# A change to a kernel

A Trainium2 kernel in raw Bass. Each change is traced through the code before it is run; then its result is given, and at the end why.

## The inputs

From the reference program:

~~~python
D_MODEL = 1024
BATCH = 1
SEQ = 512
DEPTH = 2
HEAD_DIM = 64
A_HEADS = 8
A_KV_HEADS = 2
B_HEADS = 8
B_KV_HEADS = 2
IDX_HEADS = 8
IDX_DIM = 64
WINDOW = 128
BLOCK = 128
TOPK_MAX = 256
ROPE_THETA = 10000.0
D_FF = ((-(-8 * D_MODEL // 3)) + 255) // 256 * 256
ALPHA = (2.0 * DEPTH) ** 0.25
BETA = (8.0 * DEPTH) ** -0.25
A_Q = A_HEADS * HEAD_DIM
A_KV = A_KV_HEADS * HEAD_DIM
B_Q = B_HEADS * HEAD_DIM
B_KV = B_KV_HEADS * HEAD_DIM
I_Q = IDX_HEADS * IDX_DIM
I_K = IDX_DIM
I_W = IDX_HEADS
_PIECES = [A_Q, A_KV, A_KV, B_Q, B_KV, B_KV, I_Q, I_K]
SPLITS = [int(v) for v in np.cumsum(_PIECES)]
D_IN = SPLITS[-1] + I_W
kernel_name = "hybrid_swa_sink_dsa_deepnorm_adaln"
_drawn_inputs = setup_inputs
def setup_inputs(seed: int = 0) -> dict:
    key = jax.random.key(seed)
    ks = jax.random.split(key, 20)
    f32 = jnp.float32
    nrm = lambda k, shape, s: jax.random.normal(k, shape, f32) * s
    x = nrm(ks[0], (BATCH, SEQ, D_MODEL), 1.0)
    c = nrm(ks[1], (BATCH, D_MODEL), 1.0)
    offset = jax.random.randint(ks[2], (BATCH, 1), 0, 1024, dtype=jnp.int32)
    positions = offset + jnp.arange(SEQ, dtype=jnp.int32)[None, :]
    w_ada = nrm(ks[3], (DEPTH, D_MODEL, 6 * D_MODEL), 0.5 * D_MODEL ** -0.5)
    b_ada = nrm(ks[4], (DEPTH, 6 * D_MODEL), 0.01)
    col_scale = np.ones((D_IN,), np.float32)
    col_scale[SPLITS[1]:SPLITS[2]] = BETA
    col_scale[SPLITS[4]:SPLITS[5]] = BETA
    w_in = nrm(ks[5], (DEPTH, D_MODEL, D_IN), D_MODEL ** -0.5) * jnp.asarray(col_scale)
    attn_sinks = nrm(ks[6], (DEPTH, A_HEADS), 1.0)
    g_a = 1.0 + nrm(ks[7], (DEPTH, A_Q), 0.02)
    g_b = 1.0 + nrm(ks[8], (DEPTH, B_Q), 0.02)
    w_o = nrm(ks[9], (DEPTH, A_Q + B_Q, D_MODEL), BETA * (A_Q + B_Q) ** -0.5)
    ln1_g = 1.0 + nrm(ks[10], (DEPTH, D_MODEL), 0.02)
    ln1_b = nrm(ks[11], (DEPTH, D_MODEL), 0.02)
    w_gate = nrm(ks[12], (DEPTH, D_MODEL, D_FF), D_MODEL ** -0.5)
    w_up = nrm(ks[13], (DEPTH, D_MODEL, D_FF), D_MODEL ** -0.5)
    w_down = nrm(ks[14], (DEPTH, D_FF, D_MODEL), BETA * D_FF ** -0.5)
    ln2_g = 1.0 + nrm(ks[15], (DEPTH, D_MODEL), 0.02)
    ln2_b = nrm(ks[16], (DEPTH, D_MODEL), 0.02)
    return {"x": x, "c": c, "positions": positions, "w_ada": w_ada, "b_ada": b_ada,
            "w_in": w_in, "attn_sinks": attn_sinks, "g_a": g_a, "g_b": g_b, "w_o": w_o,
            "ln1_g": ln1_g, "ln1_b": ln1_b, "w_gate": w_gate, "w_up": w_up, "w_down": w_down,
            "ln2_g": ln2_g, "ln2_b": ln2_b}
def setup_inputs(seed=0):
    import zlib
    import numpy as np
    out = dict(_drawn_inputs(seed))
    spreads = {}
    factors = {'attn_sinks': 4.013, 'g_a': 6.032, 'g_b': 5.72}
    for name, (base, spread) in spreads.items():
        noise = np.random.default_rng([zlib.crc32(name.encode()), seed]).standard_normal(out[name].shape)
        drawn = base * np.exp(spread * noise) if base else spread * noise
        out[name] = __import__('jax').numpy.asarray(drawn.astype(out[name].dtype))
    for name, factor in factors.items():
        out[name] = (out[name] * factor).astype(out[name].dtype)
    return out
~~~

## The kernel

This version passes the check below. Parts that the changes do not touch are left out, as marked.

~~~python
from contextlib import ExitStack
import numpy as np
import concourse.bass as bass
from concourse import mybir
F32 = mybir.dt.float32
F32R = mybir.dt.float32r
I32 = mybir.dt.int32
ALU = mybir.AluOpType
ACT = mybir.ActivationFunctionType
P = 128
D_MODEL, SEQ, DEPTH = 1024, 512, 2
HD = 64
# ... lines 13 to 20 left out
T = SEQ // P
KD = D_MODEL // P
HALF = D_MODEL // 2
FC = D_FF // P
FG = (12, FC - 12)
PW = 1024
CW = (512, 328, 512, 256, 512)
CK = (2, 2, 2, 4, 2)
CP = tuple(KD // k for k in CK)
C0P = tuple(sum(CP[:c]) for c in range(5))
WO_P = sum(CP)
GU_P = (WO_P + 8, WO_P + 8 + 2 * FG[0] + FG[0])
DN_P = (GU_P[0] + 2 * FG[0], GU_P[1] + 2 * FG[1])
NP = DN_P[1] + FG[1]
RING = 4
assert NP % RING == 0 and NP == 92 and D_MODEL == 1024 and SEQ == 512
PHASES = [(C0P[c], CP[c]) for c in range(5)] + [(WO_P, 4), (WO_P + 4, 4)]
for _g in range(2):
    PHASES += [(DN_P[_g], FG[_g] // 2), (DN_P[_g] + FG[_g] // 2, FG[_g] // 2)]
# ... lines 40 to 45 stand in the diff
SC_AT = (None, 0, 256, 640)
SC_W = 1152
P_RING = 4
QB_BANK = 5
# ... lines 50 to 76 left out
SUM_FIRST = ((1, 3, 5, 7), (8, 9, 10))
# ... lines 78 to 82 left out
def keys_of(unit):
    kind, t = unit
    lo = max(t - 1, 0) * P if kind == "A" else 0
    return lo, (t + 1) * P
def build_trunk(nc, x, c_col, positions, inv_freq, weights, w_ada, b_ada, b_gate, ln_col, ln_row, sinks, g_col, out):
    with ExitStack() as ctx:
        def sb(name, shape, dt=F32, on=ctx):
            return on.enter_context(nc.sbuf_tensor(name, shape, dt))
        def sem(name):
            return ctx.enter_context(nc.semaphore(name))
        bank = [ctx.enter_context(nc.psum_tensor(f"bank{i}", [P, 512], F32)) for i in range(8)]
        w_raw = sb("w_raw", [P, RING, PW])
# ... lines 95 to 100 stand in the diff
        ada_w = sb("ada_w", [P, RING, PW])
        ada_acc = sb("ada_acc", [P, 2, PW])
        gt_row = sb("gt_row", [P, D_MODEL])
        g_row = sb("g_row", [P, D_MODEL])
        b_row = sb("b_row", [P, D_MODEL])
# ... lines 106 to 149 left out
        first_ada += [queries[:, n * PW:(n + 1) * PW] for n in range(4)]
        first_ada += [keys[:, n * PW:(n + 1) * PW] for n in range(2)]
        first_ada += [pT[:, 2 * n:2 * n + 2, :].rearrange("p a s -> p (a s)") for n in range(2)]
        first_ada += [pq[:, 0, 2 * n:2 * n + 2, :].rearrange("p a s -> p (a s)") for n in range(2)]
        first_ada += [pk[:].rearrange("p t n -> p (t n)"), g_row[:]]
        with ExitStack() as ffn:
            gu_hi = sb("gu_hi", [P, FG[0], SEQ], F32R, on=ffn)
            gu_lo = sb("gu_lo", [P, FG[0], SEQ], F32R, on=ffn)
# ... lines 158 to 163 stand in the diff
        x_in = [sem(f"x_in{i}") for i in range(T)]
        small_in = sem("small_in")
        pos_in = sem("pos_in")
        row_in = sem("row_in")
# ... lines 168 to 172 left out
        hi_ready = sem("hi_ready")
        lo_ready = sem("lo_ready")
        piece_used = sem("piece_used")
# ... lines 176 to 214 left out
        z_done = sem("z_done")
        xhat_ready = sem("xhat_ready")
        affine_done = sem("affine_done")
        gate_read = sem("gate_read")
        gu_ready = sem("gu_ready")
        gu_hi_ready = sem("gu_hi_ready")
        gu_lo_ready = sem("gu_lo_ready")
        ada_used = sem("ada_used")
# ... lines 223 to 231 left out
        gate_in = [sem("gate_in0"), sem("gate_in1")]
        gt_spread = sem("gt_spread")
        gt_taken = sem("gt_taken")
# ... lines 235 to 240 stand in the diff
        def ring_place(n):
            return n if n < ASIDE[0] else n - len(ASIDE)
        def ring_lap(n):
            return (ring_place(n) - 2 * KD) // RING + 1
# ... lines 245 to 248 left out
        def converted(l, p):
            return l * NP + p + 1
        def used(l, p):
            return RING + l * NP + p + 1
# ... lines 253 to 256 left out
        def slot(l, p):
            return (l * NP + p) % RING
# ... lines 259 to 276 left out
        def at_tile(stage, t):
            return T * stage + t + 1
# ... lines 279 to 288 left out
        def at_z(l, q, t):
            return 24 * l + 4 * (q - WO0) + t + 1
        def rs_index(l, r):
            return 16 * l + r
        def qk_bank(c, t):
# ... lines 294 to 299 stand in the diff
            return bank[3 + n % 2] if n < QB_FREE else bank[(QB_BANK, 3, 4)[(n - QB_FREE) % 3]]
        def on_dve(u, h):
            return u >= 6 and h in DVE_HEADS
        dve_heads = 2 * len(DVE_HEADS)
        def wait_pT(eng, l, u, h):
            flat = [(a, b) for a in range(8) for b in range(HEADS) if (a, b) <= (u, h)]
            n_dve = sum(on_dve(a, b) for a, b in flat)
            if on_dve(u, h):
                eng.wait_ge(pT_dve, l * dve_heads + n_dve)
            else:
                eng.wait_ge(pT_act, l * (64 - dve_heads) + len(flat) - n_dve)
# ... lines 311 to 313 left out
        def rope_views(c, t):
            heads = (8, 4, 8, 2, 8)[c]
            v = pk[:, t, 0:heads * HD] if c in (1, 3) else pq[:, (c // 2) % 2, t, :]
            parts = scratch if c % 2 == 0 else gt_row
            return heads, [a.rearrange("p (h d) -> p h d", h=heads)
                           for a in (v, parts[:, 0:heads * HD], parts[:, 512:512 + heads * HD])]
        def rotate(engine, c, t, src=None):
# ... lines 321 to 331 left out
        block = ctx.enter_context(nc.Block())
# ... lines 333 to 359 left out
        def _(pool):
            fetched = [2 * KD]
            def ada_fetch(upto):
                while fetched[0] < upto:
                    n = fetched[0]
                    if n in ASIDE:
                        fetched[0] += 1
                        continue
                    pool.wait_ge(ada_used, ring_place(n) - RING + 1)
                    if n < 2 * KD + RING:
                        pool.wait_ge(mod_reduced, 2)
                    pool.dma_start(ada_w[:, n % RING, :], w_ada[n // KD, n % KD]).then_inc(ada_in[n % RING], 16)
                    fetched[0] += 1
# ... lines 373 to 398 left out
            def gained_low_half(l, j):
# ... lines 400 to 402 left out
                nc.gpsimd.tensor_tensor(w_lo[:, p % RING, :], w_raw[:, p % RING, :],
                                        w_hi[:, p % RING, :].bitcast(F32), ALU.subtract).then_inc(lo_ready, 1)
            def affine(stage, t):
                pool.wait_ge(row_in, 32 * stage)
                pool.wait_ge(x_transposed, at_tile(stage, t))
# ... lines 408 to 412 left out
                for half in range(2):
                    cols = slice(half * HALF, (half + 1) * HALF)
                    m = nc.gpsimd.tensor_tensor(xs[:, t, cols], xs[:, t, cols], b_row[:, cols], ALU.add)
                m.then_inc(affine_done, 1)
            def ln_rows(stage):
                if stage > 1:
# ... lines 419 to 424 stand in the diff
            nc.gpsimd.memset(ones[:], 1.0).then_inc(consts, 1)
            pool.wait_ge(pool_step, 3)
            nc.gpsimd.affine_select(out=ident[:], in_=ident[:], compare_op=ALU.not_equal, fill=1.0, base=0,
                                    pattern=[[-1, P]], channel_multiplier=1).then_inc(consts, 1)
            nc.gpsimd.affine_select(out=band[:, 0:P], in_=band[:, 0:P], compare_op=ALU.is_ge, fill=NEG, base=-1,
                                    pattern=[[1, P]], channel_multiplier=-1).then_inc(consts, 1)
            nc.gpsimd.affine_select(out=band[:, P:2 * P], in_=band[:, P:2 * P], compare_op=ALU.is_ge, fill=NEG,
                                    base=0, pattern=[[-1, P]], channel_multiplier=1).then_inc(consts, 1)
            summed = 0
            for g in range(2):
                first, total = SUM_FIRST[g][:2]
# ... lines 436 to 442 left out
            for l in range(DEPTH):
# ... lines 444 to 480 left out
                for i in range(64 + LAG_ROOT):
                    if i in ROPE_AT:
                        rope(l, 4, ROPE_AT.index(i))
                    if i == ROPE_AT[-1]:
                        pool.wait_ge(roped, at_roped(l, 4, T - 1))
                        pool.dma_start(scratch[:], b_gate[2 * l].to_broadcast([P, D_MODEL])).then_inc(gate_in[0], 16)
# ... lines 487 to 490 left out
                    if i in GAIN_AT:
                        gain(l, GAIN_AT.index(i))
                    if i in WO_AT:
                        gained_low_half(l, WO_AT.index(i))
                if l == 0:
                    ada_fetch(5 * KD + RING)
                ln_rows(2 * l + 1)
                for t in range(T):
# ... lines 499 to 511 stand in the diff
        @block.tensor
        def _(pe):
            nc.tensor.sem_inc(piece_used, RING)
            def wait_piece(l, p):
                pe.wait_ge(hi_ready, converted(l, p))
                pe.wait_ge(lo_ready, converted(l, p))
            def split_product(dst, a_hi, a_lo, b_hi, b_lo, first, last):
# ... lines 519 to 542 left out
            def first_mod(g, vector, first):
                if not vector:
                    pe.wait_ge(ada_summed, (3, 5)[g])
                part = ada_acc[:, g, :] if vector else first_ada[SUM_FIRST[g][1]]
# ... lines 547 to 577 left out
            def accumulate(l, q, j0, j1, a_hi, a_lo, nk, width, wait_tile, wait_rows=None):
                p0, n = PHASES[q]
                for j in range(j0, j1):
# ... lines 581 to 583 left out
                    for t in range(T):
                        if j == 0:
                            wait_tile(t)
                        rows = slice(t * P, (t + 1) * P)
# ... lines 588 to 811 left out
            def head_values(l, u, h):
                kind, t = UNITS[u]
                lo, hi = keys_of(UNITS[u])
# ... lines 815 to 834 left out
            def project_qb(l, t, j):
# ... lines 836 to 840 left out
                rows = slice(t * P, (t + 1) * P)
# ... lines 842 to 851 left out
            def out_first(l, t):
# ... lines 853 to 858 left out
                rows = slice(t * P, (t + 1) * P)
# ... lines 860 to 872 left out
            def attention(l):
                in_bank2 = ("chunk", 3)
                for i in range(64 + LAG_Y):
# ... lines 876 to 892 left out
                        out_first(l, WO0_ORDER[i - 64 - LAG_V])
                    if i in QB_AT:
                        transpose_q(l, 4, QB_AT.index(i), in_bank2)
                        in_bank2 = ("qb", QB_AT.index(i))
# ... lines 897 to 902 stand in the diff
                def first_product(j, half):
                    cols = slice(half * 256, (half + 1) * 256)
                    dst = bank[b0 + j][:, cols]
                    s = (s0 + j) % RING
                    def product_of(w_part, h_part, first=False, last=False):
                        for k in range(KD):
                            m = pe.matmul(dst, w_part[:, s, k * P:(k + 1) * P], h_part[:, k, cols],
                                          start=first and k == 0, stop=last and k == KD - 1)
                        return m
                    if half == 0:
                        pe.wait_ge(gate_read if j % 2 == 0 else gu_ready, gu_before(l, g) + j // 2 + 1)
                        pe.wait_ge(z_done, at_z(l, WO1, j))
                        pe.wait_ge(hi_ready, converted(l, GU_P[g] + j))
                    if j == 0:
                        pe.wait_ge(h_hi, at_tile(2 * l + 1, 2 * half + 1))
# ... lines 918 to 930 left out
                def product(j, cols):
                    s = (s0 + j) % RING
                    for k in range(KD):
                        w = slice(k * P, (k + 1) * P)
                        m = split_product(bank[b0 + j][:, cols], w_hi[:, s, w], w_lo[:, s, w],
                                          hT_hi[:, k, cols], hT_lo[:, k, cols], k == 0, k == KD - 1)
                    return m
# ... lines 938 to 961 left out
            def down(l, g, half):
                q = DN00 + 2 * g + half
                last = (g, half) == (1, 1)
# ... lines 965 to 1005 left out
            for l in range(DEPTH):
# ... lines 1007 to 1045 left out
                for t in range(T):
                    finish_tile(l, WO1, t, hT_hi, hT_lo, wait_wo1)
                    if t == 0:
                        pe.wait_ge(z_done, at_z(l, WO0, T - 1))
# ... lines 1050 to 1056 stand in the diff
        def _(act):
            conv = [0]
            def convert(l, upto):
                while conv[0] < min(l * NP + upto, DEPTH * NP):
                    p = conv[0]
                    if WO_P <= p % NP < WO_P + 8:
                        act.wait_ge(weight_gained, 8 * l + p % NP - WO_P + 1)
                    else:
                        act.wait_ge(raw_in[p % RING], 16 * (p // RING + 1))
                    act.wait_ge(piece_used, p + 1)
                    nc.scalar.activation(w_hi[:, p % RING, :], w_raw[:, p % RING, :], ACT.Copy).then_inc(hi_ready, 1)
                    conv[0] += 1
# ... lines 1069 to 1133 left out
            def relu(l, i, h):
                act.wait_ge(idx_scored, 24 * l + 8 * i + h + 1)
                part = index_bank(h)[:, 0:(IDX_TILES[i] + 1) * P]
                nc.scalar.activation(part, part, ACT.Relu).then_inc(relu_done, 1)
            def exponential(l, u, h):
                lo, hi = keys_of(UNITS[u])
# ... lines 1140 to 1144 left out
            def copy_p(l, u, h):
                lo, hi = keys_of(UNITS[u])
# ... lines 1147 to 1164 left out
            def split_y(l, u):
                kind, t = UNITS[u]
# ... lines 1167 to 1190 left out
            def feed(l, g):
                p0 = GU_P[g]
                f0 = gu_before(l, g)
                s0 = slot(l, p0)
                with act.Fori(0, FG[g] // 2) as i:
                    for f in range(2):
                        act.wait_ge(piece_used, i * 4 + used(l, p0 + 2 * f))
                        nc.scalar.activation(silu_g[:, f, :], bank[GU_BANK[g] + 2 * f][:], ACT.Silu)\
                            .then_inc(gate_read, 1)
                        for j in (2 * f + 4, 2 * f + 5):
                            s = (s0 + j) % RING
                            act.wait_ge(raw_in[s], i * 16 + 16 * ((l * NP + p0 + j) // RING + 1))
                            act.wait_ge(piece_used, i * 4 + (l * NP + p0 + j + 1))
                            nc.scalar.activation(w_hi[:, s, :], w_raw[:, s, :], ACT.Copy).then_inc(hi_ready, 1)
                        act.wait_ge(gu_ready, i * 2 + (f0 + f + 1 + 2))
# ... lines 1206 to 1211 stand in the diff
            for dst, src in ((modb[:], b_ada), (lnc[:], ln_col), (gcol[:], g_col)):
                act.dma_start(dst, src).then_inc(small_in, 16)
            act.dma_start(nsink[:], sinks.to_broadcast([P, DEPTH, HEADS])).then_inc(small_in, 16)
            act.wait_ge(c_in, 16)
            nc.scalar.activation(cc[:, 1, :], cc[:, 0, :], ACT.Silu).then_inc(rope_table, 1)
            nc.scalar.sem_inc(gate_read, 2)
# ... lines 1218 to 1229 left out
            for l in range(DEPTH):
# ... lines 1231 to 1268 left out
                convert(l, GU_P[0] + 3)
                for t in range(2, T):
                    build_h(2 * l + 1, t, 0, GU_P[0] + 4)
                feed(l, 0)
# ... lines 1273 to 1280 stand in the diff
                        build_h(2 * l + 2, t, 4, 0)
                    convert(l + 1, 3)
                    for t in range(2, T):
                        build_h(2 * l + 2, t, 4, 4)
            n = rs_index(DEPTH - 1, 12 + T - 1)
# ... lines 1286 to 1289 left out
        def _(dve):
            steps = [0]
            top_step = {t: 0 for t in IDX_TILES}
            conv = [0]
# ... lines 1294 to 1297 left out
            def convert(l, upto):
                while conv[0] < min(l * NP + upto, DEPTH * NP):
                    p = conv[0]
                    dve.wait_ge(hi_ready, p + 1)
                    if WO_P + 4 <= p % NP < WO_P + 8:
                        dve.wait_ge(weight_gained, 8 * l + p % NP - WO_P + 1)
                        dve.wait_ge(lo_ready, p)
                    nc.vector.tensor_tensor(w_lo[:, p % RING, :], w_raw[:, p % RING, :],
                                            w_hi[:, p % RING, :].bitcast(F32), ALU.subtract).then_inc(lo_ready, 1)
                    conv[0] += 1
# ... lines 1308 to 1313 left out
            def first_vector(g):
                for i, n in enumerate(VECTOR_FIRST[g]):
# ... lines 1316 to 1319 left out
                    for half in range(2):
                        cols = slice(half * HALF, (half + 1) * HALF)
                        done = 8 * g + 2 * i + half
# ... lines 1323 to 1652 left out
            def feed(l, g):
# ... lines 1654 to 1657 left out
                def low_half(i, j):
                    s = (s0 + j) % RING
                    dve.wait_ge(hi_ready, i * 4 + converted(l, p0 + j))
                    nc.vector.tensor_tensor(w_lo[:, s, :], w_raw[:, s, :], w_hi[:, s, :].bitcast(F32),
                                            ALU.subtract).then_inc(lo_ready, 1)
# ... lines 1663 to 1674 left out
                for i0, i1 in ((0, 1), (1, 5), (5, 6)) if with_ada else ((0, FG[g] // 2),):
                    with dve.Fori(i0, i1) as i:
                        for f in range(2):
# ... lines 1678 to 1687 left out
                            nc.vector.tensor_tensor(gu_lo[:, at, :], gu[:, f:f + 1, :],
                                                    gu_hi[:, at, :].bitcast(F32), ALU.subtract)\
                                .then_inc(gu_lo_ready, 1)
                            dve.wait_ge(gu_lo_ready, i * 2 + (f0 + f + 1))
                        if with_ada and i1 == 5:
                            dve.wait_ge(mod_reduced, i + 4)
                            for half in range(2):
                                nc.vector.tensor_reduce(mod_sum[:, 4 * half:4 * half + 4],
                                                        bank[2 + half][:].rearrange("p (k s) -> p k s", k=4),
                                                        mybir.AxisListType.X, ALU.add).then_inc(mod_summed, 1)
                            dve.wait_ge(mod_summed, i * 2)
                            nc.vector.tensor_tensor(mod[:, bass.ds(i + 4, 1), :], mod_sum[:].unsqueeze(1),
                                                    modb[:, bass.ds(i + 4, 1), :], ALU.add).then_inc(mod_taken, 1)
# ... lines 1701 to 1706 stand in the diff
            dve.wait_ge(rope_table, 1)
            first_vector(0)
            first_vector(1)
# ... lines 1710 to 1712 left out
            step(nc.vector.tensor_scalar(nsink[:], nsink[:], -1.0, None, ALU.mult))
# ... lines 1714 to 1723 left out
            for l in range(DEPTH):
# ... lines 1725 to 1775 left out
                convert(l, DN_P[0] + 5)
                take_gate(l, 1, 4)
                for t in range(2, T):
                    affine(2 * l + 1, t)
# ... lines 1780 to 1794 stand in the diff
                    residual(l, DN10, t, False)
                convert(l, NP)
                if l + 1 < DEPTH:
                    last_tiles(l, DN11, 4)
# ... lines 1799 to 1815 left out
    for half in range(2):
# ... lines 1817 to 1837 left out
def kernel(x, c, positions, w_ada, b_ada, w_in, attn_sinks, g_a, g_b, w_o,
# ... lines 1839 to 1850 left out
    rows = np.stack([np.stack([g, b]) for l in range(DEPTH)
                     for g, b in ((ln1_g[l], ln1_b[l]), (ln2_g[l], ln2_b[l]))])
    before = np.concatenate([np.stack([one, zero])[None], rows[:-1]])
# ... lines 1854 to 1877 left out
~~~

## The check

Each version is built for the chip and then run in the instruction-level simulator with its race detector on. The run must end, and the outputs must be finite and agree with the reference within bounds. A version can fail by a data race, a semaphore race, a deadlock, NaN or inf, wrong values, a read of memory that it has not written, or a refusal by the build. The simulator fills memory that was never written with NaN and refuses most reads of bytes that still belong to an earlier tile. The race detector takes semaphore waits and drains, with what follows from them, as order. Queue order serves between TensorE's matmuls and transposes, except in the row-tile case below; on another engine it does not order a compute instruction's write after an earlier compute instruction's read, whatever the distance. It also counts as data races, when nothing orders them, two engines on one PSUM bank and 32-partition quadrant, reads included; two matmuls from different row tiles of one tiling mode into one bank and quadrant; and two Pool instructions in which different Q7 cores both read or both write the same 16 partitions, the cores being counted from each operand's start partition. A wait on an engine's compute instruction covers its earlier compute instructions. Most reads of SBUF or PSUM bytes last written under another tensor's name are refused, padding included.

## Change 1, to the kernel above

~~~diff
--- before.py
+++ after.py
@@ -40,6 +40,24 @@
 WO0, WO1, DN00, DN01, DN10, DN11 = range(5, 11)
 BANKS = {0: 0, 1: 4, 2: 0, 3: 0, WO0: 0, WO1: 4, DN00: 0, DN01: 4, DN10: 4, DN11: 0}
 GU_BANK = (4, 0)
+SEVEN = (1,)
+SEVEN_F = FG[1]
+UNIT_ROWS = HALF
+COLS = SEQ // 2
+A_BANK, C_BANK, E_BANK = (0, 1), 2, 3
+def unit_order():
+    first = [("G1", 0), ("S2", 0), ("S3", 0), ("G2", 0), ("S1", 0), ("U2", 0)]
+    for f in range(SEVEN_F):
+        ahead = f + 1 < SEVEN_F
+        first += [("G1", f + 1)] if ahead else []
+        first += [("U2", f)] if f > 0 else []
+        first += [("S2", f + 1)] if ahead else []
+        first += [("S4", f)]
+        first += [("S3", f + 1), ("G2", f + 1), ("S1", f + 1)] if ahead else []
+    return first
+OWN_UNITS = [u for u in unit_order() if u[0] not in ("G2", "U2")]
+UNIT_SLOT = {"S2": (0, 0), "S4": (0, 1), "G1": (1, 0), "U2": (1, 1), "S3": (2, 0), "G2": (2, 1), "S1": (3, 0)}
+SUMS = ("S1", "S3", "S2", "S4")
 UNITS = [("A", t) for t in range(T)] + [("B", 0), ("B", 1), ("B", 3), ("B", 2)]
 IDX_TILES = (3, 2, 1)
 WO0_ORDER = (0, 3, 1, 2)
@@ -95,6 +113,16 @@
         w_hi = sb("w_hi", [P, RING, PW], F32R)
         w_lo = sb("w_lo", [P, RING, PW], F32R)
         xs = sb("xs", [P, T, D_MODEL])
+        with ExitStack() as behind:
+            hT_hi_raw = sb("hT_hi_raw", [P, KD, SEQ], on=behind)
+            hT_lo_raw = sb("hT_lo_raw", [P, KD, SEQ], on=behind)
+            t4_lo = sb("t4_lo", [P, KD // 2, COLS], F32R, on=behind)
+            sb("ada_slots", [P, RING - 1, PW], on=behind)
+            t4_hi = sb("t4_hi", [P, KD // 2, COLS], F32R, on=behind)
+            t2_hi = sb("t2_hi", [P, KD // 2, COLS], F32R, on=behind)
+            sb("second_acc_and_gate", [P, 2, PW], on=behind)
+            t1_hi = sb("t1_hi", [P, KD // 2, COLS], F32R, on=behind)
+            t1_lo = sb("t1_lo", [P, KD // 2, COLS], F32R, on=behind)
         hT_hi = sb("hT_hi", [P, KD, SEQ], F32R)
         hT_lo = sb("hT_lo", [P, KD, SEQ], F32R)
         scratch = sb("scratch", [P, PW])
@@ -158,6 +186,21 @@
             silu_g = sb("silu_g", [P, 2, SEQ], on=ffn)
             gu = sb("gu", [P, 2, SEQ], on=ffn)
             ztmp = sb("ztmp", [P, HALF], on=ffn)
+            with ExitStack() as unrounded:
+                t2_raw = sb("t2_raw", [P, PW], on=unrounded)
+            t2_lo = sb("t2_lo", [P, KD // 2, COLS], F32R, on=ffn)
+        def quarters(row):
+            return row.rearrange("p (k s) -> p k s", k=KD // 2)
+        t1_a, t1_b = quarters(g_row[:]), quarters(b_row[:])
+        t2_b, t4_b = quarters(t2_raw[:]), quarters(scratch[:])
+        b11 = (slice(0, KD // 2), slice(0, COLS))
+        b12 = (slice(0, KD // 2), slice(COLS, SEQ))
+        b21 = (slice(KD // 2, KD), slice(0, COLS))
+        b22 = (slice(KD // 2, KD), slice(COLS, SEQ))
+        sum_at = {"S1": (0, 0), "S3": (1, 0), "S4": (2, 0)}
+        silu_out, gu_out = silu_g[:, 0, :], gu[:, 0, :]
+        p1_copy, p167_copy = silu_g[:, 1, 0:COLS], silu_g[:, 1, COLS:SEQ]
+        p16_copy = [gu[:, 1, 0:COLS], gu[:, 1, COLS:SEQ]]
         raw_in = [sem(f"raw_in{i}") for i in range(RING)]
         ada_first_in = [sem(f"ada_first_in{i}") for i in range(2 * KD)]
         ada_in = [sem(f"ada_in{i}") for i in range(RING)]
@@ -235,6 +278,28 @@
         dve_step = sem("dve_step")
         rope_angle = sem("rope_angle")
         rope_table = sem("rope_table")
+        t_raw = sem("t_raw")
+        t_step = sem("t_step")
+        t_hi_ready = sem("t_hi_ready")
+        t_lo_ready = sem("t_lo_ready")
+        weights_summed = sem("weights_summed")
+        unit_hi = sem("unit_hi")
+        unit_lo = sem("unit_lo")
+        p1_done = sem("p1_done")
+        p2_done = sem("p2_done")
+        p3_done = sem("p3_done")
+        p4_done = sem("p4_done")
+        p5_done = sem("p5_done")
+        p6_done = sem("p6_done")
+        p7_done = sem("p7_done")
+        p1_taken = sem("p1_taken")
+        p16_taken = sem("p16_taken")
+        p167_taken = sem("p167_taken")
+        gate1_summed = sem("gate1_summed")
+        gate2_summed = sem("gate2_summed")
+        up2_summed = sem("up2_summed")
+        silu1_done = sem("silu1_done")
+        gu1_ready = sem("gu1_ready")
         def mod_column(g, k, n):
             b, at = (2 + k // 4, (k % 4) * P) if g == 0 else (6, k * 64)
             return bank[b][:, at:at + n]
@@ -294,6 +359,36 @@
             return {0: 4 + t, 2: (4, 6, 7, 4)[t], 4: 2}[c]
         def index_bank(h):
             return bank[4 + (h + 2) % 4]
+        def seven(l, g):
+            return g == 1 and l in SEVEN
+        def lap7(l):
+            return SEVEN.index(l)
+        def at_f(l, f):
+            return lap7(l) * SEVEN_F + f + 1
+        def at_own(l, kind, f):
+            return lap7(l) * len(OWN_UNITS) + OWN_UNITS.index((kind, f)) + 1
+        def at_sum(l, kind, f):
+            return lap7(l) * 4 * SEVEN_F + 4 * f + SUMS.index(kind) + 1
+        def gate_piece(f):
+            return GU_P[1] + 2 * f
+        def up_piece(f):
+            return GU_P[1] + 2 * f + 1
+        def unit_place(kind, f):
+            return (3, 1) if (kind, f) == ("S4", SEVEN_F - 1) else UNIT_SLOT[kind]
+        def unit_in(w, kind, f):
+            s, half = unit_place(kind, f)
+            s = (s + GU_P[1]) % RING
+            return w[:, s, half * UNIT_ROWS:(half + 1) * UNIT_ROWS]
+        def sum_row(kind, f):
+            return ada_w[:, SUMS.index(kind) if kind != "S4" else 2, (f % 2) * UNIT_ROWS:(f % 2 + 1) * UNIT_ROWS]
+        def unit_raw(l, kind, f):
+            if kind in ("S1", "S3", "S4"):
+                return sum_row(kind, f)
+            s = slot(l, up_piece(f) if kind == "U2" else gate_piece(f))
+            half = int(kind in ("G2", "U2"))
+            return w_raw[:, s, half * UNIT_ROWS:(half + 1) * UNIT_ROWS]
+        def raw_ready(eng, l, p):
+            eng.wait_ge(raw_in[slot(l, p)], 16 * ((l * NP + p) // RING + 1))
         def gu_before(l, g):
             return l * FC + g * FG[0]
         def s_bank(n):
@@ -419,6 +514,56 @@
                     pool.wait_ge(affine_done, at_tile(stage - 2, T - 1))
                 pool.dma_start(g_row[:], ln_row[stage - 1, 0:1, :].to_broadcast([P, D_MODEL])).then_inc(row_in, 16)
                 pool.dma_start(b_row[:], ln_row[stage - 1, 1:2, :].to_broadcast([P, D_MODEL])).then_inc(row_in, 16)
+            t_steps = [0]
+            def t_op(out, a, b, op):
+                t_steps[0] += 1
+                nc.gpsimd.tensor_tensor(out, a, b, op).then_inc(t_step, 1)
+                pool.wait_ge(t_step, t_steps[0])
+            def input_sums(l):
+                def hi(block):
+                    return hT_hi[(slice(None),) + block].bitcast(F32)
+                def lo(block):
+                    return hT_lo[(slice(None),) + block].bitcast(F32)
+                pool.wait_ge(piece_used, used(l, DN_P[0] - 1))
+                pool.wait_ge(affine_done, at_tile(2 * l, T - 1))
+                def own(x, block):
+                    return x[(slice(None),) + block]
+                t_op(t1_a, hi(b12), hi(b11), ALU.subtract)
+                t_op(t1_b, lo(b12), lo(b11), ALU.subtract)
+                t_op(t1_b, t1_a, t1_b, ALU.add)
+                t_op(t2_b, hi(b22), t1_b, ALU.subtract)
+                nc.gpsimd.tensor_tensor(t2_b, t2_b, lo(b22), ALU.add).then_inc(t_raw, 2)
+                pool.wait_ge(t_raw, 4 * lap7(l) + 2)
+                pool.wait_ge(gt_taken, 2 * l + 2)
+                t_op(t4_b, hi(b21), t2_b, ALU.subtract)
+                nc.gpsimd.tensor_tensor(t4_b, t4_b, lo(b21), ALU.add).then_inc(t_raw, 1)
+                t_op(own(hT_lo_raw, b12), lo(b22), lo(b12), ALU.subtract)
+                t_op(own(hT_hi_raw, b12), hi(b22), hi(b12), ALU.subtract)
+                nc.gpsimd.tensor_tensor(own(hT_lo_raw, b12), own(hT_hi_raw, b12), own(hT_lo_raw, b12), ALU.add)\
+                    .then_inc(t_raw, 1)
+            def weight_sums(l):
+                def free(kind, f):
+                    if f >= 2:
+                        pool.wait_ge(unit_lo, at_own(l, kind, f - 2))
+                for f in range(SEVEN_F):
+                    gate, up = w_raw[:, slot(l, gate_piece(f)), :], w_raw[:, slot(l, up_piece(f)), :]
+                    raw_ready(pool, l, up_piece(f))
+                    free("S1", f)
+                    nc.gpsimd.tensor_tensor(sum_row("S1", f), up[:, 0:HALF], up[:, HALF:PW], ALU.add)\
+                        .then_inc(weights_summed, 1)
+                    raw_ready(pool, l, gate_piece(f))
+                    free("S3", f)
+                    nc.gpsimd.tensor_tensor(sum_row("S3", f), gate[:, 0:HALF], up[:, 0:HALF], ALU.subtract)\
+                        .then_inc(weights_summed, 1)
+                    pool.wait_ge(unit_lo, at_own(l, "G1", f))
+                    pool.wait_ge(weights_summed, at_sum(l, "S3", f))
+                    nc.gpsimd.tensor_tensor(gate[:, 0:HALF], sum_row("S1", f), gate[:, 0:HALF], ALU.subtract)\
+                        .then_inc(weights_summed, 1)
+                    free("S4", f)
+                    pool.wait_ge(weights_summed, at_sum(l, "S2", f))
+                    nc.gpsimd.tensor_tensor(sum_row("S4", f), gate[:, HALF:PW], gate[:, 0:HALF], ALU.subtract)\
+                        .then_inc(weights_summed, 1)
+                pool.wait_ge(p5_done, at_f(l, SEVEN_F - 1))
             nc.gpsimd.memset(minus_half[:], -0.5).then_inc(pool_step, 1)
             nc.gpsimd.memset(ident[:], 0.0).then_inc(pool_step, 1)
             nc.gpsimd.memset(band[:], 0.0).then_inc(pool_step, 1)
@@ -499,13 +644,25 @@
                     rsqrt(l, 8 + t)
                 if l == 0:
                     base = 5 * KD + RING
-                    with pool.Fori(0, FG[0] // 2) as i:
+                    turns = FG[0] // 2 - int(0 in SEVEN)
+                    with pool.Fori(0, turns) as i:
                         for j in range(KD):
                             pool.wait_ge(ada_used, i * KD + (ring_place(base + j) - RING + 1))
                             pool.dma_start(ada_w[:, j % RING, :], w_ada[i + (base + j) // KD, (base + j) % KD])\
                                 .then_inc(ada_in[j % RING], 16)
-                    fetched[0] = base + KD * FG[0] // 2
-                    ada_fetch(6 * DEPTH * KD)
+                    fetched[0] = base + KD * turns
+                    if l not in SEVEN:
+                        ada_fetch(6 * DEPTH * KD)
+                if l in SEVEN:
+                    input_sums(l)
+                    if l == 0:
+                        ada_fetch(6 * DEPTH * KD - KD)
+                        pool.wait_ge(ada_used, ring_place(6 * DEPTH * KD - KD))
+                    weight_sums(l)
+                    if l == 0:
+                        pool.wait_ge(unit_lo, at_own(l, "S4", SEVEN_F - 1))
+                        pool.wait_ge(p4_done, at_f(l, SEVEN_F - 1))
+                        ada_fetch(6 * DEPTH * KD)
                 ln_rows(2 * l + 2)
                 for t in range(T if l + 1 < DEPTH else T - 1):
                     rsqrt(l, 12 + t)
@@ -897,6 +1054,93 @@
                     if (i - LAG_Y) % 8 == 7 and i > LAG_Y:
                         transpose_y(l, (i - LAG_Y) // 8, in_bank2)
                         in_bank2 = ("y", (i - LAG_Y) // 8)
+            def gate_up_seven(l):
+                parts = {"G1": (hT_hi, hT_lo, b11), "G2": (hT_hi, hT_lo, b21), "S4": (hT_hi, hT_lo, b22),
+                         "S3": (hT_hi, hT_lo, b12)}
+                rows = {"S1": (t1_hi, t1_lo), "S2": (t2_hi, t2_lo), "U2": (t4_hi, t4_lo)}
+                def product(dst, kind, f, first, last):
+                    if kind in rows:
+                        m_hi, m_lo = rows[kind]
+                    else:
+                        hi, lo, block = parts[kind]
+                        m_hi, m_lo = hi[(slice(None),) + block], lo[(slice(None),) + block]
+                    hi, lo = unit_in(w_hi, kind, f), unit_in(w_lo, kind, f)
+                    if kind == "G2":
+                        pe.wait_ge(hi_ready, converted(l, gate_piece(f)))
+                    elif kind == "U2":
+                        pe.wait_ge(hi_ready, converted(l, up_piece(f)))
+                    else:
+                        pe.wait_ge(unit_hi, at_own(l, kind, f))
+                    for k in range(KD // 2):
+                        w = hi[:, k * P:(k + 1) * P]
+                        pe.matmul(dst, w, m_hi[:, k, :], start=first and k == 0, stop=False,
+                                  skip_group_check=not first)
+                        pe.matmul(dst, w, m_lo[:, k, :], start=False, stop=False, skip_group_check=not first)
+                    if kind == "G2":
+                        pe.wait_ge(lo_ready, converted(l, gate_piece(f)))
+                    elif kind == "U2":
+                        pe.wait_ge(lo_ready, converted(l, up_piece(f)))
+                    else:
+                        pe.wait_ge(unit_lo, at_own(l, kind, f))
+                    for k in range(KD // 2):
+                        m = pe.matmul(dst, lo[:, k * P:(k + 1) * P], m_hi[:, k, :], start=False,
+                                      stop=last and k == KD // 2 - 1, skip_group_check=not first)
+                    return m
+                def a_sum(f):
+                    return bank[A_BANK[f % 2]][:, 0:COLS]
+                def c_sum(f):
+                    return bank[C_BANK][:, (f % 2) * COLS:(f % 2 + 1) * COLS]
+                def e_sum(f):
+                    return bank[E_BANK][:, (f % 2) * COLS:(f % 2 + 1) * COLS]
+                def p1(f):
+                    if f >= 2:
+                        pe.wait_ge(gu1_ready, at_f(l, f - 2))
+                    product(a_sum(f), "G1", f, True, True).then_inc(p1_done, 1)
+                def p6(f):
+                    if f == 0:
+                        pe.wait_ge(t_lo_ready, 4 * lap7(l) + 2)
+                    pe.wait_ge(p1_taken, at_f(l, f))
+                    product(a_sum(f), "S2", f, False, True).then_inc(p6_done, 1)
+                def p7(f):
+                    if f == 0:
+                        pe.wait_ge(t_lo_ready, 4 * lap7(l) + 4)
+                    pe.wait_ge(p16_taken, at_f(l, f))
+                    product(a_sum(f), "S3", f, False, True).then_inc(p7_done, 1)
+                def p4(f):
+                    pe.wait_ge(p167_taken, at_f(l, f))
+                    product(a_sum(f), "U2", f, False, True).then_inc(p4_done, 1)
+                def p2(f):
+                    if f >= 2:
+                        pe.wait_ge(gate1_summed, at_f(l, f - 2))
+                    product(c_sum(f), "G2", f, True, True).then_inc(p2_done, 1)
+                def p5(f):
+                    if f >= 2:
+                        pe.wait_ge(gate2_summed, at_f(l, f - 2))
+                    product(e_sum(f), "S1", f, True, True).then_inc(p5_done, 1)
+                def p3(f):
+                    pe.wait_ge(up2_summed, at_f(l, f))
+                    product(e_sum(f), "S4", f, False, True).then_inc(p3_done, 1)
+                def slots_used(done, f, pieces):
+                    pe.wait_ge(done, at_f(l, f))
+                    nc.tensor.sem_inc(piece_used, pieces)
+                pe.wait_ge(z_done, at_z(l, DN00, T - 1))
+                for part in (p1, p2, p6, p5, p7):
+                    part(0)
+                for f in range(1, SEVEN_F):
+                    p1(f)
+                    p4(f - 1)
+                    p6(f)
+                    p3(f - 1)
+                    if f == SEVEN_F - 1:
+                        slots_used(p3_done, f - 1, 2 * SEVEN_F - 3)
+                    p7(f)
+                    p2(f)
+                    p5(f)
+                f = SEVEN_F - 1
+                p4(f)
+                slots_used(p4_done, f, 2)
+                p3(f)
+                slots_used(p3_done, f, 1)
             def gate_up(l, g):
                 s0 = slot(l, GU_P[g])
                 b0 = GU_BANK[g]
@@ -1050,7 +1294,10 @@
                     else:
                         transpose_x(2 * l + 1, t - 1, 0)
                 for g in range(2):
-                    gate_up(l, g)
+                    if seven(l, g):
+                        gate_up_seven(l)
+                    else:
+                        gate_up(l, g)
                     down(l, g, 0)
                     down(l, g, 1)
         @block.scalar
@@ -1206,6 +1453,91 @@
                         nc.scalar.activation(gu_hi[:, bass.ds(i * 2 + f, 1), :], gu[:, f:f + 1, :], ACT.Copy)\
                             .then_inc(gu_hi_ready, 1)
                 conv[0] += 4 * (FG[g] // 2)
+            def split_input(l, n):
+                hi, raw = ((t1_hi[:], t1_b), (t2_hi[:], t2_b), (t4_hi[:], t4_b),
+                           (hT_hi[(slice(None),) + b12], hT_lo_raw[(slice(None),) + b12]))[n]
+                act.wait_ge(t_raw, 4 * lap7(l) + (2, 2, 3, 4)[n])
+                if n == 1:
+                    act.wait_ge(gt_spread, 2 * l + 2)
+                elif n == 2 and l == 0:
+                    act.wait_ge(ada_used, ring_place(6 * DEPTH * KD - KD))
+                nc.scalar.activation(hi, raw, ACT.Copy).then_inc(t_hi_ready, 1)
+            def feed_seven(l):
+                def unit(kind, f):
+                    s, half = unit_place(kind, f)
+                    if kind in ("S1", "S3", "S2", "S4"):
+                        act.wait_ge(weights_summed, at_sum(l, kind, f))
+                    else:
+                        raw_ready(act, l, up_piece(f) if kind == "U2" else gate_piece(f))
+                    if f == 0:
+                        act.wait_ge(piece_used, used(l, GU_P[1] - RING + s))
+                    elif s == UNIT_SLOT[kind][0]:
+                        done = {"G1": p1_done, "G2": p2_done, "S4": p3_done, "U2": p4_done, "S1": p5_done,
+                                "S2": p6_done, "S3": p7_done}[kind]
+                        act.wait_ge(done, at_f(l, f - 1))
+                    nc.scalar.activation(unit_in(w_hi, kind, f), unit_raw(l, kind, f), ACT.Copy)\
+                        .then_inc(hi_ready if kind in ("G2", "U2") else unit_hi, 1)
+                def take_p1(f):
+                    act.wait_ge(p1_done, at_f(l, f))
+                    if f >= 1:
+                        act.wait_ge(gate1_summed, at_f(l, f - 1))
+                    nc.scalar.activation(p1_copy, bank[A_BANK[f % 2]][:, 0:COLS], ACT.Copy).then_inc(p1_taken, 1)
+                def take_p16(f):
+                    act.wait_ge(p6_done, at_f(l, f))
+                    if f >= 2:
+                        act.wait_ge(gate2_summed, at_f(l, f - 2))
+                    nc.scalar.activation(p16_copy[f % 2], bank[A_BANK[f % 2]][:, 0:COLS], ACT.Copy)\
+                        .then_inc(p16_taken, 1)
+                def take_p167(f):
+                    act.wait_ge(p7_done, at_f(l, f))
+                    if f >= 1:
+                        act.wait_ge(up2_summed, at_f(l, f - 1))
+                    nc.scalar.activation(p167_copy, bank[A_BANK[f % 2]][:, 0:COLS], ACT.Copy).then_inc(p167_taken, 1)
+                def silu_first(f):
+                    act.wait_ge(gate1_summed, at_f(l, f))
+                    nc.scalar.activation(silu_out[:, 0:COLS], silu_out[:, 0:COLS], ACT.Silu).then_inc(silu1_done, 1)
+                def silu_second(f):
+                    act.wait_ge(gate2_summed, at_f(l, f))
+                    nc.scalar.activation(silu_out[:, COLS:SEQ], silu_out[:, COLS:SEQ], ACT.Silu).then_inc(gate_read, 1)
+                def high_half(f):
+                    act.wait_ge(gu_ready, gu_before(l, 1) + f + 1 + 2)
+                    nc.scalar.activation(gu_hi[:, f, :], gu_out, ACT.Copy).then_inc(gu_hi_ready, 1)
+                for kind in ("G1", "S2", "S3", "G2", "S1", "U2"):
+                    unit(kind, 0)
+                take_p1(0)
+                unit("G1", 1)
+                silu_first(0)
+                take_p16(0)
+                unit("S2", 1)
+                unit("S4", 0)
+                take_p167(0)
+                unit("S3", 1)
+                unit("G2", 1)
+                for f in range(1, SEVEN_F):
+                    ahead = f + 1 < SEVEN_F
+                    unit("S1", f)
+                    take_p1(f)
+                    if ahead:
+                        unit("G1", f + 1)
+                    unit("U2", f)
+                    take_p16(f)
+                    if ahead:
+                        unit("S2", f + 1)
+                    unit("S4", f)
+                    silu_second(f - 1)
+                    take_p167(f)
+                    if ahead:
+                        unit("S3", f + 1)
+                    else:
+                        conv[0] += 2 * SEVEN_F
+                        convert(l, DN_P[1] + 1)
+                    high_half(f - 1)
+                    if ahead:
+                        unit("G2", f + 1)
+                    silu_first(f)
+                convert(l, DN_P[1] + 2)
+                silu_second(SEVEN_F - 1)
+                high_half(SEVEN_F - 1)
             act.dma_start(cc[:, 0, :], c_col).then_inc(c_in, 16)
             act.dma_start(angles[:, 0, 0:32], inv_freq.to_broadcast([P, 32])).then_inc(pos_in, 16)
             act.dma_start(angles[:, 0, 32:36].bitcast(I32), positions).then_inc(pos_in, 16)
@@ -1273,8 +1605,14 @@
                 act.wait_ge(h_lo, at_tile(2 * l + 1, T - 1))
                 act.wait_ge(h_hi, at_tile(2 * l + 1, T - 1))
                 act.dma_start(scratch[:], b_gate[2 * l + 1].to_broadcast([P, D_MODEL])).then_inc(gate_in[1], 16)
-                convert(l, GU_P[1] + 4)
-                feed(l, 1)
+                if l in SEVEN:
+                    for n, upto in enumerate((DN_P[0] + 8, DN_P[0] + 9, DN_P[0] + 10, GU_P[1])):
+                        convert(l, upto)
+                        split_input(l, (0, 1, 3, 2)[n])
+                    feed_seven(l)
+                else:
+                    convert(l, GU_P[1] + 4)
+                    feed(l, 1)
                 convert(l, NP)
                 if l + 1 < DEPTH:
                     for t in range(2):
@@ -1701,6 +2039,91 @@
                 if with_ada:
                     dve.wait_ge(mod_taken, ADA_COLUMNS)
                 conv[0] += 4 * (FG[g] // 2)
+            def split_input(l, n):
+                hi, lo, raw = ((t1_hi[:], t1_lo[:], t1_b), (t2_hi[:], t2_lo[:], t2_b), (t4_hi[:], t4_lo[:], t4_b),
+                               tuple(x[(slice(None),) + b12] for x in (hT_hi, hT_lo, hT_lo_raw)))[n]
+                dve.wait_ge(t_raw, 4 * lap7(l) + (2, 3, 3, 4)[n])
+                dve.wait_ge(t_hi_ready, 4 * lap7(l) + (1, 2, 4, 3)[n])
+                nc.vector.tensor_tensor(lo, raw, hi.bitcast(F32), ALU.subtract).then_inc(t_lo_ready, 1)
+            def unit(l, kind, f):
+                if kind == "G2":
+                    dve.wait_ge(hi_ready, converted(l, gate_piece(f)))
+                    dve.wait_ge(weights_summed, at_sum(l, "S4", f))
+                elif kind == "U2":
+                    dve.wait_ge(hi_ready, converted(l, up_piece(f)))
+                else:
+                    dve.wait_ge(unit_hi, at_own(l, kind, f))
+                nc.vector.tensor_tensor(unit_in(w_lo, kind, f), unit_raw(l, kind, f),
+                                        unit_in(w_hi, kind, f).bitcast(F32), ALU.subtract)\
+                    .then_inc(lo_ready if kind in ("G2", "U2") else unit_lo, 1)
+            def feed_seven(l):
+                def sum_gate1(f):
+                    dve.wait_ge(p2_done, at_f(l, f))
+                    dve.wait_ge(p1_taken, at_f(l, f))
+                    nc.vector.tensor_tensor(silu_out[:, 0:COLS], bank[C_BANK][:, (f % 2) * COLS:(f % 2 + 1) * COLS],
+                                            p1_copy, ALU.add).then_inc(gate1_summed, 1)
+                def sum_gate2(f):
+                    dve.wait_ge(p3_done, at_f(l, f))
+                    dve.wait_ge(p16_taken, at_f(l, f))
+                    nc.vector.tensor_tensor(silu_out[:, COLS:SEQ], bank[E_BANK][:, (f % 2) * COLS:(f % 2 + 1) * COLS],
+                                            p16_copy[f % 2], ALU.add).then_inc(gate2_summed, 1)
+                def sum_up2(f):
+                    dve.wait_ge(p5_done, at_f(l, f))
+                    dve.wait_ge(p167_taken, at_f(l, f))
+                    nc.vector.tensor_tensor(gu_out[:, COLS:SEQ], bank[E_BANK][:, (f % 2) * COLS:(f % 2 + 1) * COLS],
+                                            p167_copy, ALU.add).then_inc(up2_summed, 1)
+                def multiply_first(f):
+                    dve.wait_ge(p4_done, at_f(l, f))
+                    dve.wait_ge(silu1_done, at_f(l, f))
+                    nc.vector.tensor_tensor(gu_out[:, 0:COLS], bank[A_BANK[f % 2]][:, 0:COLS], silu_out[:, 0:COLS],
+                                            ALU.mult).then_inc(gu1_ready, 1)
+                def multiply_second(f):
+                    dve.wait_ge(gate_read, gu_before(l, 1) + f + 1 + 2)
+                    dve.wait_ge(up2_summed, at_f(l, f))
+                    nc.vector.tensor_tensor(gu_out[:, COLS:SEQ], gu_out[:, COLS:SEQ], silu_out[:, COLS:SEQ],
+                                            ALU.mult).then_inc(gu_ready, 1)
+                def low_half(f):
+                    dve.wait_ge(gu_hi_ready, gu_before(l, 1) + f + 1)
+                    nc.vector.tensor_tensor(gu_lo[:, f, :], gu_out, gu_hi[:, f, :].bitcast(F32), ALU.subtract)\
+                        .then_inc(gu_lo_ready, 1)
+                    dve.wait_ge(gu_lo_ready, gu_before(l, 1) + f + 1)
+                unit(l, "S1", 0)
+                unit(l, "U2", 0)
+                unit(l, "G1", 1)
+                sum_gate1(0)
+                unit(l, "S2", 1)
+                unit(l, "S4", 0)
+                unit(l, "S3", 1)
+                unit(l, "G2", 1)
+                for f in range(1, SEVEN_F):
+                    ahead = f + 1 < SEVEN_F
+                    sum_up2(f - 1)
+                    unit(l, "S1", f)
+                    if ahead:
+                        unit(l, "G1", f + 1)
+                    multiply_first(f - 1)
+                    unit(l, "U2", f)
+                    if ahead:
+                        unit(l, "S2", f + 1)
+                    sum_gate2(f - 1)
+                    unit(l, "S4", f)
+                    multiply_second(f - 1)
+                    if ahead:
+                        unit(l, "S3", f + 1)
+                    sum_gate1(f)
+                    if ahead:
+                        unit(l, "G2", f + 1)
+                    else:
+                        conv[0] += 2 * SEVEN_F
+                        convert(l, DN_P[1] + 1)
+                    low_half(f - 1)
+                f = SEVEN_F - 1
+                sum_up2(f)
+                multiply_first(f)
+                sum_gate2(f)
+                convert(l, DN_P[1] + 2)
+                multiply_second(f)
+                low_half(f)
             nc.vector.sem_inc(gu_ready, 2)
             dve.wait_ge(consts, 4)
             nc.vector.sem_inc(ada_used, 2 * KD)
@@ -1780,15 +2203,27 @@
                     convert(l, DN_P[0] + 4 + t)
                 for half in range(2):
                     q = DN00 + half
-                    convert(l, PHASES[q][0] + PHASES[q][1] + (3, 2)[half])
+                    ahead = (3, 0 if l in SEVEN else 2)[half]
+                    convert(l, PHASES[q][0] + PHASES[q][1] + ahead)
+                    if l in SEVEN:
+                        for n in ((0, 1), (3, 2))[half]:
+                            split_input(l, n)
+                        if half == 1:
+                            for kind in ("G1", "S2", "S3", "G2"):
+                                unit(l, kind, 0)
                     for t in range(T):
                         residual(l, q, t, True)
                     if (l, half) == (0, 0):
                         ada_group(10)
-                convert(l, GU_P[1] + 4)
-                feed(l, 1)
+                if l in SEVEN:
+                    feed_seven(l)
+                else:
+                    convert(l, GU_P[1] + 4)
+                    feed(l, 1)
                 convert(l, DN_P[1] + 5)
                 if l == 0:
+                    if l in SEVEN:
+                        dve.wait_ge(p6_done, at_f(l, SEVEN_F - 1))
                     ada_group(11)
                 for t in range(T):
                     convert(l, DN_P[1] + 5 + t)
~~~

### Trace

1. The hunks, in order.
- Constants: `SEVEN = (1,)`, so only l = 1, g = 1 takes the new path. D_FF = 2816, FC = 22, SEVEN_F = 10, COLS = 256, banks A = 0/1, C = 2, E = 3. WO_P = 18, GU_P = (26, 62), DN_P = (50, 82).
- `behind`: tensors `hT_hi_raw`, `hT_lo_raw`, `t4_*`, `t2_hi`, `t1_*`, freed at once, so they lie under later tensors.
- `t2_raw` under `t2_lo`; views `t1_a` (g_row), `t1_b` (b_row), `t4_b` (scratch).
- 22 new semaphores; count and slot helpers.
- Pool: `input_sums`, `weight_sums`, and their calls.
- TensorE: `gate_up_seven`. ScalarE and VectorE: `split_input`, `unit`, `feed_seven`, and their calls.

2. Aliases, per partition from the end of `xs`. `hT_hi_raw` 0–16 KiB is `hT_hi`; `hT_lo_raw` 16–32 is `hT_lo`; `t4_lo` 32–36 is `scratch`; 36–48 is `ada_w` slots 0–2; `t4_hi` 48–52 is `ada_w` slot 3; `t2_hi` 52–56 is `ada_acc[:,0]`; 56–64 is `ada_acc[:,1]` and `gt_row`; `t1_hi` 64–68 is `g_row`; `t1_lo` 68–72 is `b_row`. The only new space in the `ffn` stack is 4 KiB for `t2_lo`; the total cannot be formed.

3. Is any byte read under a name that did not write it? Pool writes block b12 as `hT_lo_raw`; ScalarE reads it as `hT_lo_raw` and writes `hT_hi` b12; VectorE reads `hT_lo_raw` and writes `hT_lo` b12; TensorE then reads `hT_hi`/`hT_lo`. `hT_hi_raw` b12 is read only by Pool's last op. `t2_raw` is read by Pool (`t4_b`), ScalarE, and VectorE, whose wait for n = 1 is `t_raw` ≥ 3, after Pool's read. `t1_a` is last read by Pool's third op, before `t_raw` 2, which ScalarE waits for before writing `t1_hi`. Pool's last read of `t1_b` is its fourth op, also before. Each in-place split reads the old name and writes the new one in a single instruction. No stale name appears.

4. Pool overwriting hT b12: earlier TensorE readers are gate_up(1,0), covered by `pool.wait_ge(piece_used, used(l, DN_P[0] - 1))`. Pool's own reads of b12 are followed by `t_step` waits. Closed. `scratch` is covered by `gt_taken` ≥ 4; the lines that raise it are left out.

5. `t_raw`: +2, +1, +1 from one engine; waits at 2, 3, 4, all values reached. `t_hi_ready` order is n = 0, 1, 3, 2, matching (1, 2, 4, 3). `t_lo_ready` order is t1, t2, b12, t4; p5(0) needs t1, and follows p6(0)'s wait at 2; p4(0) needs t4, and follows p7(0)'s wait at 4. Consistent.

6. `hi_ready`/`lo_ready` counts. At `convert(l, GU_P[1])` the count is 92+62 = 154. G2(f) raises it to converted(62+2f), U2(f) to converted(63+2f). ScalarE order: G2(0), U2(0), G2(1), U2(1), ... U2(9): 20 increments, then `conv[0] += 20` and piece 82. VectorE has the same alternation. Match.

7. Raw slots: (92+62+2f) % 4 gives gate slots 2, 0, 2, ... and up slots 3, 1, .... The refill loop of `w_raw` is left out; `lo_ready` is the printed counter that follows the last read of a raw slot. Gate piece: the VectorE G2 unit waits `weights_summed` S4(f), follows VectorE's S2(f), which waits ScalarE's S2(f). Up piece: VectorE U2(f) follows ScalarE U2(f), which follows S1(f) and S3(f) waits. All readers precede the increment. Any dependence of the refill on `piece_used` cannot be judged from printed lines.

8. Pool writes S2 in place over `gate[:, 0:HALF]` after `unit_lo` G1(f), covering both G1 readers, and after `weights_summed` S3(f), covering its own reads. S4(f) shares `ada_w[:,2]` half f%2 with S4(f-2), closed by `free`.

9. Unit slots in `w_hi`/`w_lo`, s = (s+62) % 4. At f = 0 the wait is `used(l, 58+s)`, the piece in slot (150+s) % 4 = (s+2) % 4. Match. For f > 0 the write waits for the previous product. S4(9) goes to (3,1), so no p3 wait is needed. Piece 82 (slot 2, S2/S4) waits `piece_used` ≥ 175; before: 4+154 = 158, +17 = 175 after p3(8), with p6(9) earlier in queue. Piece 83 needs 176, given by +2 after p4(9): slots 3 and 0 (G1/U2, S3/G2), done. Piece 85 slot 1 (S1, S4(9)) after the last +1. Total 20.

10. PSUM bank A. p1(f) waits `gu1_ready`(f-2); take_p1, take_p16, take_p167 alternate with p6, p7, p4 through the `_taken` waits. multiply_first(f) follows p4(f), hence p167_taken. Accumulation without start onto bits set by p1 holds, as no other start touches that bank.

11. Bank C (2), both halves in one bank, which the check treats as one conflict unit; the Trainium skill, "PSUM — Partial Sum Buffer", says a different address in the same bank and quadrant still collides. Does p2(f) come after sum_gate1(f-1)? Its own wait is only `gate1_summed`(f-2). But p6(f) waits `p1_taken`(f), and take_p1(f) waits `gate1_summed`(f-1). Closed. Is p2(f+1) after sum_gate1(f)? Same chain. sum_gate1(f) waits p2(f). Closed.

12. Bank E (3). TensorE order per trip: p1(f), p4(f-1), p6(f), p3(f-1), p7(f), p2(f), p5(f). sum_up2(f-1) lies between p5(f-1) and p3(f-1) by waits. sum_gate2(f-1) reads bank 3 after p3(f-1). Must p5(f), writing the other half, wait for it? Its line: `pe.wait_ge(gate2_summed, at_f(l, f - 2))`, only f-2. Transitive chains into p5(f): it waits `unit_lo` S1(f), `lo_ready` G2(f), `unit_lo` S3(f), all issued on VectorE before `sum_gate2(f - 1)` in trip f (S1(f) at the start, G2(f), S3(f) in trip f-1). p7(f) waits `p16_taken`(f); take_p16(f) waits `gate2_summed`(f-2). ScalarE's `unit_hi` S1(f) is first in trip f; `silu_second(f - 1)`, which waits `gate2_summed`(f-1), comes later, as does take_p167(f), which TensorE awaits only at p4(f), after p5(f). With f = 1: p5(1) has no `gate2_summed` wait, writes bank 3 columns 256:512; sum_gate2(0) reads columns 0:256 after `p3_done` 1 and `p16_taken` 1. The reverse order is also missing: before sum_gate2(0), VectorE waits `p5_done` 1, `p4_done` 1, `hi_ready` U2(1), `unit_hi` S2(2) (ScalarE waited p6(1)), none reaching p5(1). TensorE write and VectorE read on bank 3 are unordered: a bank conflict.

13. Remaining places. `silu_out[:, 0:COLS]`: sum_gate1(f) overwrites after multiply_first(f-1) read it on VectorE; it waits p2(f), and no printed wait on `gu1_ready`(f-1) reaches p2(f) directly, but S4(f), `gu_ready` chains are later; p2(f) waits `lo_ready` G2(f), earlier than that multiply; p7(f) waits take_p16(f), no cover. A further suspect, met in the same trip, after step 12's pair. Algebra: gate cols1 = P1+P2, gate cols2 = P1+P6+P5... `sum_gate2` reads P5+P3 with P1+P6, up2 = P1+P6+P7+P5, up1 = P1+P6+P7+P4 with sign carried by t4 = B21−t2; this matches Winograd's form with gate and up as row blocks. No wait cycle shows in trips 0, 1 and 9. The new Pool operands all start at partition 0 and stay in SBUF; each new VectorE op has at most one PSUM input.

14. Weighing. The build should accept the operands, barring the unknown space total. The unordered pair p5(1) against sum_gate2(0) on bank 3 stands on every schedule, since no wait links them in either direction. The forecast is a data race, reported in the first trips of `gate_up_seven` in layer 1.

Verdict before the run: it fails with a data race (chance of passing: 12 in 100).

### Result

The version failed with a data race.

~~~text
PsumBankConflict: PSUM bank conflict (core 0): DVE READ(bank3) and the earlier PE WRITE(bank3) both use PSUM bank 3, partitions 0-31, and nothing orders them: the earlier instruction is PE instruction #5255 and engine DVE is only synchronized with PE instructions through #5229.
Prior Instruction I-6245 :  PE Matmult out=[dt.float32@bank3_set+256:[[512, 128], [1, 256]]] in=[dt.float32r@t1_lo_set:[[1024, 128], [1, 256]], dt.float32r@w_hi_set+1024:[[4096, 128], [1, 128]]] start_tensor_calc=False stop_tensor_calc=False tile_size=(128, 128) tile_position=(0, 0) 
Current Instruction I-12038 : DVE TensorTensor wait:S[p16_taken]>=1 out=[dt.float32@silu_g_set+256:[[1024, 128], [1, 256]]] in=[dt.float32@bank3_set:[[512, 128], [1, 256]], dt.float32@gu_set+512:[[1024, 128], [1, 256]]] op=AluOpType.add  update:S[gate2_summed]++1
~~~

## Trying a fix

Step 12 found it. PE I-6245 reads `t1_lo` and writes bank 3 from column 256, so it belongs to `p5(1)`; DVE I-12038, with `p16_taken` ≥ 1, is `sum_gate2(0)`. `p5(f)` must wait for `gate2_summed` of f - 1, because both halves share the bank.

~~~diff
--- before.py
+++ after.py
@@ -1115,6 +1115,6 @@
                     product(c_sum(f), "G2", f, True, True).then_inc(p2_done, 1)
                 def p5(f):
-                    if f >= 2:
-                        pe.wait_ge(gate2_summed, at_f(l, f - 2))
+                    if f >= 1:
+                        pe.wait_ge(gate2_summed, at_f(l, f - 1))
                     product(e_sum(f), "S1", f, True, True).then_inc(p5_done, 1)
                 def p3(f):
~~~

Every `sum_gate2(f - 1)` now precedes `p5(f)`. Its own prerequisites reach only `p3(f - 1)` and `p6(f)`, both earlier on TensorE, so no cycle appears. Bank 2 is already ordered through `p1_taken`. The suspect of step 13 is closed by `gate_read`, whose producer waited for `gate2_summed` of f - 1, a VectorE instruction after `multiply_first(f - 1)`. What remains is a later fault in the left-out refills or the last down phases. Chance of passing: 79 in 100.

The patched version passed the check.

The run confirms that the one wait in `p5` is enough for the check; the patched version was not run on a chip. The patch cures the fault: the write to bank 3 now follows the read. It gives up the overlap of `p5(f)` with `sum_gate2(f - 1)`, so the column halves of bank 3 no longer act as a double buffer. `p2` needs no mend, since `take_p1` already orders it.

## Why change 1 failed

The rule is that of the check and of the Trainium skill, "PSUM — Partial Sum Buffer": two engines on one bank and quadrant collide even on disjoint columns. Before the change, group 1 of layer 1 ran `gate_up`. Its printed `product` gives each `j` its own `bank[b0 + j]`; the loop around it, with its waits, is left out.

A chip would be harmed when the two accesses overlap in time: that page reports `PSUM_COLLISION` and wrong reads (not run).

The trace in hindsight. Step 12 decided it. Step 13 is false in "A further suspect". VectorE issues `multiply_second(f - 1)` before `sum_gate1(f)`, and it waits for `gate_read`, raised by `silu_second(f - 1)`. That waits for `gate2_summed` of f - 1, and `sum_gate2(f - 1)` follows `multiply_first(f - 1)` on VectorE, so the earlier read is covered. The patched version keeps those lines and passes. The space doubt of step 2 is settled: the build accepted it. Steps 4 and 7 rested on left-out lines (`gt_taken`, the `w_raw` refill).

To carry over. When a change double-buffers TensorE output by column halves of one PSUM bank and relaxes the wait to `f - 2`, check that each write is still ordered against the other engine's read of the other half. The unit of conflict is bank and quadrant, not address.
